# A change to a kernel

A Trainium2 kernel in raw Bass. Each change is traced through the code before it is run; then its result is given, and at the end why.

## The inputs

From the reference program:

~~~python
D_MODEL = 1024
BATCH = 1
SEQ = 256
DEPTH = 2
DEC_BATCH = 8
DEC_SEQ = 4
PAST_LEN = 1024
PAGE_SIZE = 128
C_CONV = 512
CONV_W = 31
N_HEADS = 8
N_KV = 2
HG = N_HEADS // N_KV
HEAD_DIM = 64
CMP_LEN = 32
CMP_STRIDE = 16
CMP_HID = 64
SLC_BLK = 64
N_SEL = 16
WINDOW = 512
ROPE_THETA = 10000.0
WIN_QBLK = 128
SLC_QBLK = 64
D_FF = ((-(-8 * D_MODEL // 3) + 255) // 256) * 256
ALPHA = (2.0 * DEPTH) ** 0.25
BETA = (8.0 * DEPTH) ** -0.25
LN_EPS = 1e-5
MASK_VALUE = -1e30
FORCE_SCORE = 1e4
KV_W = N_KV * HEAD_DIM
SPLIT_SIZES = (C_CONV, C_CONV, N_HEADS * HEAD_DIM, KV_W, KV_W, KV_W, KV_W, KV_W, KV_W, 3 * N_HEADS, D_MODEL, D_MODEL)
D_IN = sum(SPLIT_SIZES)
SCALE = HEAD_DIM ** -0.5
kernel_name = 'hybrid_conformer_nsa_decode_step'
~~~

The reference program's inputs, by name, type and shape:

~~~text
x_prompt: float32 [1, 256, 1024]
x_sample: float32 [8, 4, 1024]
cache_cmp_k: float32 [2, 80, 128, 2, 64]
cache_cmp_v: float32 [2, 80, 128, 2, 64]
cache_slc_k: float32 [2, 80, 128, 2, 64]
cache_slc_v: float32 [2, 80, 128, 2, 64]
state_win_k: float32 [2, 8, 512, 2, 64]
state_win_v: float32 [2, 8, 512, 2, 64]
state_conv: float32 [2, 8, 30, 512]
page_table: int32 [8, 8]
w_in: float32 [2, 1024, 4376]
cmp_pe_k: float32 [2, 32, 64]
cmp_w1_k: float32 [2, 32, 64, 64]
cmp_w2_k: float32 [2, 64, 64]
cmp_pe_v: float32 [2, 32, 64]
cmp_w1_v: float32 [2, 32, 64, 64]
cmp_w2_v: float32 [2, 64, 64]
conv_w: float32 [2, 31, 512]
conv_b: float32 [2, 512]
conv_ln_g: float32 [2, 512]
conv_ln_b: float32 [2, 512]
w_conv_out: float32 [2, 512, 1024]
w_attn_out: float32 [2, 512, 1024]
w_o: float32 [2, 1024, 1024]
ln1_g: float32 [2, 1024]
ln1_b: float32 [2, 1024]
w_gate: float32 [2, 1024, 2816]
w_up: float32 [2, 1024, 2816]
w_down: float32 [2, 2816, 1024]
ln2_g: float32 [2, 1024]
ln2_b: float32 [2, 1024]
~~~

## The kernel

This version passes the check below. Parts that the changes do not touch are left out, as marked.

~~~python
from contextlib import ExitStack
import numpy as np
import concourse.bass as bass
from concourse import mybir
F32 = mybir.dt.float32
F32R = mybir.dt.float32r
I32 = mybir.dt.int32
ALU = mybir.AluOpType
ACT = mybir.ActivationFunctionType
AX = mybir.AxisListType.X
P = 128
DEPTH, D_MODEL, SEQ, DEC_B, DEC_T = 2, 1024, 256, 8, 4
TOK = SEQ + DEC_B * DEC_T
NEW = DEC_B * DEC_T
PAST, PAGE, POOL = 1024, 128, 80
C_CONV, CONV_W = 512, 31
N_HEADS, N_KV, HD = 8, 2, 64
HG = N_HEADS // N_KV
CMP_LEN, STRIDE, SLC_BLK, WINDOW = 32, 16, 64, 512
D_FF = 2816
ALPHA = (2.0 * DEPTH) ** 0.25
EPS = 1e-5
SCALE = HD ** -0.5
MASKED = -1e30
GELU_C = 0.7978845608028654
KD = D_MODEL // P
KC = C_CONV // P
KF = D_FF // P
NCMP_P = (SEQ - CMP_LEN) // STRIDE + 1
NCMP_S = (PAST + DEC_T - CMP_LEN) // STRIDE + 1
PAGES = PAST // PAGE
HALF = SEQ // P
TAIL = CONV_W - 1
CH_IN = 8 + 6 + 4 + 16
CH_MIX = KD
CH_WO = KD
CH_GU = 2 * KF
CH_DOWN = KF
CHUNKS = CH_IN + CH_MIX + CH_WO + CH_GU + CH_DOWN
O_MIX = CH_IN
O_WO = O_MIX + 2 * KD
O_GU = O_WO + KD
O_DOWN = O_GU + 2 * KF
OUTS = O_DOWN + KD
SLOTS = 3
PAIRS = 3
AHEAD = SLOTS + PAIRS
EARLY = 18
FIRST_GU = CH_IN + CH_MIX + CH_WO
LEAD = EARLY + PAIRS
PG_SLOTS = 3
SMALL = {}
_at = 0
for _n, _w in [("conv_w", KC * CONV_W), ("conv_b", KC), ("cg", KC), ("cb", KC), ("g1", KD), ("b1", KD), ("g2", KD),
               ("b2", KD), ("nsa", KD * 24), ("pek", 16), ("pev", 16)]:
    SMALL[_n] = slice(_at, _at + _w)
    _at += _w
N_SMALL = _at
CONST = {}
_at = 0
for _n, _w in [("ident", P), ("turn", P), ("mean_d", P), ("mean_c", P), ("group", P), ("cos", TOK), ("sin", TOK),
               ("causal", 2 * P), ("cmp_mask", HALF * 16), ("seen", HALF), ("new_mask", 2 * NEW), ("win_mask", 4),
               ("head", 8), ("spread", 2 * P), ("own_kv", 2), ("block", 14), ("masked", 14)]:
    CONST[_n] = slice(_at, _at + _w)
    _at += _w
N_CONST = _at
JOBS = [("g", 0)] + [("u", n) for n in range(4)] + [("g", 1)] + [("u", n) for n in range(4, 8)]
FILLS = {("g", 0): (2, 2, 1), ("g", 1): (1, 1, 1), ("u", 6): (0, 0, 1), ("u", 7): (0, 0, 1)}
C_WIN, C_NW, C_CMP, C_NS, C_SLC, C_END = 0, 512, 544, 608, 640, 1664
def make_constants():
    c = np.zeros((P, N_CONST), np.float32)
    r = np.arange(P)
    c[:, CONST["ident"]] = np.eye(P)
    turn = np.zeros((P, P))
    for m in range(P):
        turn[m + 32 if m % 64 < 32 else m - 32, m] = -1.0 if m % 64 < 32 else 1.0
    c[:, CONST["turn"]] = turn
    c[:, CONST["mean_d"]] = 1.0 / D_MODEL
    c[:, CONST["mean_c"]] = 1.0 / C_CONV
    c[:, CONST["group"]] = (r[:, None] // 16 == r[None, :] // 16)[:, :]
    c[:, CONST["group"]] = (r[:, None] // 16 == r[None, :] // 16) & (r[:, None] % 4 == r[None, :] % 4)
    pos = np.concatenate([np.arange(SEQ), np.tile(PAST + np.arange(DEC_T), DEC_B)]).astype(np.float32)
    inv = np.float32(10000.0) ** (-np.arange(HD // 2, dtype=np.float32) / np.float32(HD // 2))
    ang = (pos[None, :] * inv[r % 32][:, None]).astype(np.float32)
    c[:, CONST["cos"]] = np.cos(ang)
    c[:, CONST["sin"]] = np.sin(ang)
    c[:, CONST["causal"]][:, P:] = np.where(r[None, :] <= r[:, None], 0.0, MASKED)
    ends = np.arange(16) * STRIDE + CMP_LEN - 1
    for t in range(HALF):
        ok = (ends[None, :] <= (t * P + r)[:, None]) & (np.arange(16) < NCMP_P)[None, :]
        c[:, CONST["cmp_mask"]][:, t * 16:t * 16 + 16] = np.where(ok, 0.0, MASKED)
        c[:, CONST["seen"]][:, t] = ok.any(1)
    for gr in range(2):
        seq, step = gr * 4 + r // 32, r % 4
        k = np.arange(NEW)
        ok = (k[None, :] // 4 == seq[:, None]) & (k[None, :] % 4 <= step[:, None])
        c[:, CONST["new_mask"]][:, gr * NEW:(gr + 1) * NEW] = np.where(ok, 0.0, MASKED)
# ... lines 98 to 106 left out
def decoder_kernel(nc, xT, consts, page_table, weights, small, w1, w2, cmp_pages, slc_pages, win, past_u,
                   yT, kv_out, p_conv_out, s_conv_out, win_out):
    with ExitStack() as ctx:
        def tile(name, *free):
            return ctx.enter_context(nc.sbuf_tensor(name, [P] + list(free), F32))
        class Signal:
            def __init__(self, name, per_layer, unit=1, ahead=True):
                self.ahead = ahead
                self.sem, self.per_layer, self.unit, self.name = ctx.enter_context(nc.semaphore(name)), per_layer, unit, name
                self.count = 0
            def __call__(self, layer, k):
                assert (-self.per_layer if self.ahead else 0) < k <= self.per_layer, (self.name, k)
                return self.sem, layer * (self.per_layer * self.unit) + (self.per_layer * self.ahead + k) * self.unit
            def up(self, instruction):
                self.count += 1
                instruction.then_inc(self.sem, self.unit)
                return self.count
            def begin(self, eng):
                eng.sem_inc(self.sem, self.per_layer * self.unit)
            def end(self):
                assert self.count == self.per_layer, (self.name, self.count, self.per_layer)
        x_hi = ctx.enter_context(nc.sbuf_tensor("x_hi", [P, KD, TOK], F32R))
        x_lo = ctx.enter_context(nc.sbuf_tensor("x_lo", [P, KD, TOK], F32R))
# ... lines 130 to 146 left out
        nsa_hi = ctx.enter_context(nc.sbuf_tensor("nsa_hi", [P, KD, 24], F32R))
        nsa_lo = ctx.enter_context(nc.sbuf_tensor("nsa_lo", [P, KD, 24], F32R))
# ... lines 149 to 158 left out
        KCR, VCR, VSL, VWI, KSL, KWI = range(6)
# ... lines 160 to 187 left out
        w_hi = ctx.enter_context(nc.sbuf_tensor("w_hi", [P, PAIRS, 8, P], F32R))
        w_lo = ctx.enter_context(nc.sbuf_tensor("w_lo", [P, PAIRS, 8, P], F32R))
# ... lines 190 to 193 left out
        table = ctx.enter_context(nc.sbuf_tensor("table", [1, DEC_B * PAGES], I32))
        bank = [ctx.enter_context(nc.psum_tensor("proj%d" % i, [P, 512], F32)) for i in range(2)]
        ps_s = ctx.enter_context(nc.psum_tensor("ps_s", [P, 2, 512], F32))
        ps_w = ctx.enter_context(nc.psum_tensor("ps_w", [P, 512], F32))
        ps_t = ctx.enter_context(nc.psum_tensor("ps_t", [P, 2, 512], F32))
        ps_o = ctx.enter_context(nc.psum_tensor("ps_o", [P, 512], F32))
        ps_m = ps_t[:, 0, :]
        ps_g = ps_t[:, 1, :]
        turn_ps = [ps_s[:, 0, :], ps_s[:, 1, :], ps_g] * 2
        stat_ps = [a[:, 0:TOK] for a in (ps_g, ps_m, ps_s[:, 0], ps_s[:, 1], ps_s[:, 0], ps_s[:, 1])]
        def k(name):
            return cst[:, CONST[name]]
        def s(name):
            return sm[:, SMALL[name]]
# ... lines 208 to 211 left out
        def slot_loads(slot, total_, slots):
            return len(range(slot, total_, slots))
# ... lines 214 to 230 left out
        w2_done = Signal("w2_done", 5)
# ... lines 232 to 240 left out
        upv_done = Signal("upv_done", 8)
        out_read = [Signal("out_read%d" % i, OUTS // 2) for i in range(2)]
        ACT_ORDER, DVE_ORDER, POOL_ORDER = 256, 512, 64
        act_order = Signal("act_order", ACT_ORDER)
# ... lines 245 to 303 left out
        x_in = ctx.enter_context(nc.semaphore("x_in"))
        first_hi = ctx.enter_context(nc.semaphore("first_hi"))
        first_lo = ctx.enter_context(nc.semaphore("first_lo"))
        const_in = ctx.enter_context(nc.semaphore("const_in"))
        table_in = ctx.enter_context(nc.semaphore("table_in"))
        zeroed = ctx.enter_context(nc.semaphore("zeroed"))
        carrier_pe = ctx.enter_context(nc.semaphore("carrier_pe"))
        carrier_sp = ctx.enter_context(nc.semaphore("carrier_sp"))
        y_stored = ctx.enter_context(nc.semaphore("y_stored"))
# ... lines 313 to 326 left out
        def before(i, total_, slots):
            if i >= slots:
                return i - slots, 0
            return max(range(i, total_, slots)), 1
        def last_use(j):
            n = j - (CHUNKS - CH_DOWN)
            if n < 0 or (8 * n + 8) % KF == 0:
                return out_done, last_out(j) + 1
            return down_used, n + 1 - sum((8 * m + 8) % KF == 0 for m in range(n))
        def page_user(i):
            return (h_done, i + 1) if i < 4 else (gpv_done, (i - 4) // 2 + 1)
        def layers(eng):
            return eng.Fori(0, DEPTH)
        block = ctx.enter_context(nc.Block())
        @block.sync
        def _(sp):
# ... lines 343 to 347 left out
            def wait_alone(sem, value):
                sp.wait_ge(sem, value)
                sp.sem_inc(carrier_sp, 1)
            def load_chunk(layer, j, source=None):
                slot = j % SLOTS
                user, back = before(j, CHUNKS, SLOTS)
                sp.wait_ge(*lo_ready(layer, user + 1 - back * CHUNKS))
                chunk_in[slot].up(sp.dma_start(wch[:, slot], weights[bass.ds(layer if source is None else source, 1), j].rearrange(
                    "a p (k n) -> p (a k) n", k=8)))
            def load_pages(layer, i, first=0, n=2 * PAGES):
# ... lines 358 to 363 left out
                def load_page(j):
                    page = sp.value_load(table[0:1, bass.ds((i % 4) * 2 * PAGES + j, 1)], min_val=0, max_val=POOL - 1)
                    sp.dma_start(pg[:, slot, bass.ds(j, 1)], source[bass.ds(layer, 1), bass.ds(page, 1)].rearrange(
                        "a b p n -> p (a b) n")).then_inc(pages_in[slot].sem, 16)
# ... lines 368 to 374 left out
            def load_window(layer, gr):
                wait_alone(*gpv_done(layer, gr))
                wait_alone(*win_stored(layer, gr))
                win_in.up(sp.dma_start(wn[:], win[bass.ds(layer, 1), 4 * gr:4 * gr + 4].rearrange("a b p n -> p (a b) n")))
            def load_past(layer):
                wait_alone(*conv_s_ready(layer, 0))
                wait_alone(*conv_stored(layer, 0))
                past_in.up(sp.dma_start(u_s[:], past_u[bass.ds(layer, 1)].rearrange("a p c b t -> p (a c) b t")))
# ... lines 383 to 405 left out
            def body(layer, more):
                for j in range(LEAD, CHUNKS):
# ... lines 408 to 422 left out
                    if more and n == 2 * PAGES:
                        load_window(layer + 1, 0)
                        load_past(layer + 1)
            lead(0, True)
            with sp.Fori(0, DEPTH - 1) as layer:
                body(layer, True)
                lead(layer + 1, False)
            body(DEPTH - 1, False)
# ... lines 431 to 439 left out
        def _(pool):
# ... lines 441 to 451 left out
            def low_part(layer, n):
                pool.wait_ge(*hi_ready(layer, n + 1))
                raw = wch[:, n % SLOTS].rearrange("p k n -> p (k n)")
                hi = w_hi[:, n % PAIRS].rearrange("p k n -> p (k n)")
                lo = w_lo[:, n % PAIRS].rearrange("p k n -> p (k n)")
                for part in range(4):
                    cols = slice(2 * part * P, 2 * (part + 1) * P)
                    last = nc.gpsimd.tensor_tensor(lo[:, cols], raw[:, cols], hi[:, cols].bitcast(F32), ALU.subtract)
                lo_ready.up(last)
# ... lines 461 to 463 left out
            with layers(pool) as layer:
                for n in range(PAIRS, EARLY + PAIRS):
                    low_part(layer, n)
                pool.wait_ge(*out_read[1](layer, KC))
                pool.wait_ge(*small_in(layer, 3))
                out = conv[:, :, SEQ:TOK].rearrange("p c (b t) -> p c b t", b=DEC_B)
                def tap_weight(w):
                    return w.unsqueeze(2).unsqueeze(3).broadcast_to([P, KC, DEC_B, DEC_T])
                def do(i):
                    pool.wait_ge(*pool_order(layer, pool_order.up(i)))
# ... lines 474 to 488 left out
        def _(pe):
# ... lines 490 to 493 left out
            pe.wait_ge(first_lo, KD)
            state = {"out": 0}
            def start_out(layer, o):
                assert o == state["out"]
                state["out"] += 1
                pe.wait_ge(*out_read[o % 2](layer, o // 2))
                return bank[o % 2][:, 0:TOK]
            def project_x(layer, o, j, first):
                ps = start_out(layer, o)
                pe.wait_ge(*lo_ready(layer, j + 1))
                hi, lo = w_hi[:, j % PAIRS], w_lo[:, j % PAIRS]
                for kb in range(KD):
                    if first is not None:
                        pe.wait_ge(*x_lo_ready(layer, first + kb + 1))
                    mm(ps, hi[:, kb], x_hi[:, kb], start=kb == 0, stop=False)
                    mm(ps, lo[:, kb], x_hi[:, kb], start=False, stop=False)
                    last = mm(ps, hi[:, kb], x_lo[:, kb], start=False, stop=kb == KD - 1)
                out_done.up(last)
            def down(layer, n):
                ps = start_out(layer, O_DOWN + n)
                for kb in range(KF):
                    if n == 0:
# ... lines 516 to 520 left out
                    hi, lo = w_hi[:, j % PAIRS, blk % 8], w_lo[:, j % PAIRS, blk % 8]
                    mm(ps, hi, hid_hi[:, kb], start=kb == 0, stop=False)
                    mm(ps, lo, hid_hi[:, kb], start=False, stop=False)
                    last = mm(ps, hi, hid_lo[:, kb], start=False, stop=kb == KF - 1)
                    if blk % 8 == 7 and kb < KF - 1:
                        down_used.up(last)
                out_done.up(last)
            def branch_out(layer, n):
                src_hi, src_lo = (conv_hi, conv_lo) if n < KD else (attn_hi, attn_lo)
                ps = start_out(layer, O_MIX + n)
                j = CH_IN + n // 2
                pe.wait_ge(*lo_ready(layer, j + 1))
                for kb in range(4):
                    if n == KD and kb in (0, 3):
                        pe.wait_ge(*attn_lo_ready(layer, 1 + kb // 3))
                    hi, lo = w_hi[:, j % PAIRS, 4 * (n % 2) + kb], w_lo[:, j % PAIRS, 4 * (n % 2) + kb]
                    mm(ps, hi, src_hi[:, kb], start=kb == 0, stop=False)
                    mm(ps, lo, src_hi[:, kb], start=False, stop=False)
                    last = mm(ps, hi, src_lo[:, kb], start=False, stop=kb == 3)
                out_done.up(last)
            def fill(layer):
                o = state["out"]
                if o < CH_IN:
                    project_x(layer, o, o, None)
                else:
                    if o == O_MIX:
                        pe.wait_ge(*conv_lo_ready(layer, 1))
                    branch_out(layer, o - O_MIX)
            def statistics(layer, n, source, mean, ready):
                ps = stat_ps[stat_done.count]
                for kb in range(n):
                    ready(kb)
                    last = mm(ps, mean, source[:, kb], start=kb == 0, stop=kb == n - 1)
                stat_done.up(last)
            def compress(layer, i):
                if i == 4:
                    pe.wait_ge(*xc_ready(layer, 1))
                    pe.wait_ge(*hs_ready(layer, 4))
                    for c in range(2):
                        for sp_ in range(8):
                            last = mm(ps_w[:, 32 * c:32 * c + 32], w1_sb[:, c, sp_], xc[:, c, sp_], start=sp_ == 0, stop=sp_ == 7)
                else:
                    slot = i % PG_SLOTS
                    pe.wait_ge(*pages_in[slot](layer, i // PG_SLOTS + 1))
                    if i < 2:
                        pe.wait_ge(*upt_ready(layer, 0))
                        pe.wait_ge(*us_read(layer, 0))
                    else:
                        pe.wait_ge(*hs_ready(layer, i - 1))
                    ps = (ps_t[:, 0], ps_w)[i % 2]
                    for c in range(2):
                        for sp_ in range(8):
                            moving = pg[:, slot, :, c * P + sp_ * 16:c * P + sp_ * 16 + 16]
                            last = mm(ps[:, 256 * c:256 * c + 256], w1_sb[:, c, sp_], moving, start=sp_ == 0, stop=sp_ == 7)
                h_done.up(last)
            def second(layer, i):
                pe.wait_ge(*hg_ready(layer, i + 1))
                pe.wait_ge(*cmp_ready(layer, i))
                g = hg[0:64, i % 2]
                pe.wait_ge(*gates_read(layer, 1))
                pe.sem_inc(carrier_pe, 1)
                if i == 4:
                    hk = g[:, 0].rearrange("e g b n -> e (g b n)")
                    hv = g[:, 1].rearrange("e g b n -> e (g b n)")
                    for gg in range(2):
                        mm(ps_o[64 * gg:64 * gg + 64, 0:16], w2_sb[0:64, 0], hk[:, 16 * gg:16 * gg + 16], start=True, stop=True)
                    last = mm(ps_o[0:32, 64:128], hv[:, 0:32], w2_sb[0:64, 1], start=True, stop=True)
                else:
                    for gg in range(2):
                        mm(ps_o[64 * gg:64 * gg + 64, 0:P], w2_sb[0:64, 0], g[:, 0, gg], start=True, stop=True)
                    for b in range(2):
                        for gg in range(2):
                            last = mm(ps_o[0:64, P + (2 * b + gg) * 64:P + (2 * b + gg) * 64 + 64], g[:, 1, gg, b],
                                      w2_sb[0:64, 1], start=True, stop=True)
                w2_done.up(last)
            def unit_scores(layer, u):
                c, t = divmod(u, HALF)
                n = P * (t + 1)
                if u % 4:
                    pe.wait_ge(*us_read(layer, u))
                else:
                    pe.wait_ge(*gpt_act(layer, u // 4 + 1))
                    pe.wait_ge(*gpt_dve(layer, u // 4 + 1))
                for g in range(2):
                    rows = slice(64 * g, 64 * g + 64)
                    toks = slice(t * P, t * P + P)
                    mm(ps_s[:, g, 0:n], q_rot[rows, c, toks], kv[rows, KSL, 0:n], start=True, stop=True)
                    mm(ps_s[:, g, 256:256 + n], q_rot[rows, c, toks], kv[rows, KWI, 0:n], start=True, stop=True)
                us_done.up(mm(ps_w[:, 0:32], q_raw[:, c, toks], kp_cmp[:, 0:32], start=True, stop=True))
            def unit_probs(u):
                base = (u % 2) * 1056
                return res[:, base:base + 1024].rearrange("p (a n) -> p a n", a=4), res[:, base + 1024:base + 1056]
            def unit_transpose(layer, u):
                t = u % HALF
                pr, pc = unit_probs(u)
                pe.wait_ge(*up_ready(layer, u + 1))
                if u % 4:
                    pe.wait_ge(*uo_ready(layer, u))
                else:
                    pe.wait_ge(*go_ready(layer, u // 4 + 1))
                for a in range(4):
                    for kt in range(t + 1):
                        at = (2 * a + kt) * P
                        pe.transpose(ps_t[:, at // 512, at % 512:at % 512 + P], pr[:, a, kt * P:kt * P + P], k("ident"))
                ut_done.up(pe.transpose(ps_o[0:32, P:2 * P], pc, k("ident")))
            def unit_values(layer, u):
                t = u % HALF
                pe.wait_ge(*upt_ready(layer, u + 1))
                mm(ps_o[:, 0:P], vp_cmp[0:32], sq[0:32, 1024:1024 + P], start=True, stop=False, skip_group_check=True)
                for g in range(2):
                    for br in range(2):
                        for kt in range(t + 1):
                            at = ((2 * g + br) * 2 + kt) * P
                            last = mm(ps_o[64 * g:64 * g + 64, 0:P], v_tok[:, br, kt, 64 * g:64 * g + 64], sq[:, at:at + P],
                                      start=False, stop=br == 1 and kt == t, skip_group_check=True)
                upv_done.up(last)
            def pages_of(gr, b):
                return (4 + 2 * gr + b // 2) % PG_SLOTS, (b % 2) * PAGES
            def group_scores(layer, gr):
                pe.wait_ge(*cmp_ready(layer, 5))
                if gr == 0:
                    pe.wait_ge(*sd_ready(layer, 1))
                else:
                    pe.wait_ge(*us_read(layer, 4))
                    pe.wait_ge(*upt_ready(layer, 4))
                for b in range(4):
                    mm(ps_m[32 * b:32 * b + 32, 32:32 + NCMP_S], qs_raw[:, 4 * gr + b], k_cmp[:, 4 * gr + b, 0:NCMP_S],
                       start=True, stop=True)
                qn = qs_rot[:, 4 * gr:4 * gr + 4].rearrange("p b g h t -> p (b g h t)")
                mm(ps_m[:, 0:32], qn, kv[:, KWI, SEQ:TOK], start=True, stop=True)
                gm_done.up(mm(ps_m[:, 96:128], qn, kv[:, KSL, SEQ:TOK], start=True, stop=True))
                for b in range(4):
                    if b % 2 == 0:
                        i = 4 + 2 * gr + b // 2
                        pe.wait_ge(*pages_in[i % PG_SLOTS](layer, i // PG_SLOTS + 1))
                    slot, first = pages_of(gr, b)
                    for h in range(2):
                        mm(ps_s[32 * b:32 * b + 32, h, :], qs_rot[:, 4 * gr + b], pg[:, slot, first + 4 * h:first + 4 * h + 4, 0:P],
                           start=True, stop=True)
                pe.wait_ge(*win_in(layer, gr + 1))
                for b in range(4):
                    last = mm(ps_w[32 * b:32 * b + 32, :], qs_rot[:, 4 * gr + b], wn[:, b, 0:WINDOW], start=True, stop=True)
                gs_done.up(last)
            def group_sum(layer, gr):
                pe.wait_ge(*gimp(layer, gr + 1))
                if gr == 0:
                    pe.wait_ge(*spread_read(layer, 1))
                gsum_done.up(mm(ps_g[:, 0:14], k("group"), imp[:, 1, 0:14], start=True, stop=True))
            def group_transpose(layer, gr):
                pe.wait_ge(*gp_ready(layer, gr + 1))
                for i in range(8):
                    pe.transpose(ps_s[:, i // 4, (i % 4) * P:(i % 4) * P + P], res[:, C_SLC + i * P:C_SLC + i * P + P], k("ident"))
                for j in range(4):
                    pe.transpose(ps_w[:, j * P:j * P + P], res[:, C_WIN + j:C_WIN + WINDOW:4], k("ident"))
                gt_done.up(pe.transpose(ps_m[:, 0:P], res[:, C_NW:C_NW + P], k("ident")))
            def group_values(layer, gr):
                pe.wait_ge(*gpt_act(layer, gr + 1))
                pe.wait_ge(*gpt_dve(layer, gr + 1))
                if gr:
                    pe.wait_ge(*uo_ready(layer, 4))
                for i in range(13):
                    for b in range(4):
                        slot, first = pages_of(gr, b)
                        if i < 8:
                            v = pg[:, slot, first + i, P:2 * P]
                        elif i < 12:
                            v = wn[:, b, WINDOW + (i - 8) * P:WINDOW + (i - 8) * P + P]
                        else:
                            v = v_misc[:, 4 * gr + b]
                        last = mm(ps_o[32 * b:32 * b + 32, 0:P], sq[:, i * P + 32 * b:i * P + 32 * b + 32], v, start=i == 0, stop=i == 12)
                gpv_done.up(last)
            def group_turn(layer, gr):
                pe.wait_ge(*gcopy_ready(layer, gr + 1))
                gout_turned.up(pe.transpose(ps_o[:, P:2 * P], group_rows, k("ident")))
            with layers(pe) as layer:
                state["out"] = 0
                for o in range(8):
                    project_x(layer, o, o, -KD if o == 0 else None)
                pe.wait_ge(*nsa_ready(layer, 1))
                pe.wait_ge(*uo_ready(layer, 0))
                for kb in range(KD):
                    dst = ps_o[0:24, 0:TOK]
                    mm(dst, nsa_hi[:, kb], x_hi[:, kb], start=kb == 0, stop=False)
                    mm(dst, nsa_lo[:, kb], x_hi[:, kb], start=False, stop=False)
# ... lines 705 to 720 left out
                compress(layer, 1)
                second(layer, 0)
                compress(layer, 2)
                second(layer, 1)
                for i in range(6):
                    if i == 0:
                        pe.wait_ge(*out_read[0](layer, 9))
                        pe.wait_ge(*out_read[1](layer, 9))
                    if i == 2:
                        pe.wait_ge(*bias_ready(layer, 1))
                    if i >= 3:
                        pe.wait_ge(*roped(layer, i - 2))
                    src = k_raw[:, i] if i < 2 else q_raw[:, i - 2]
                    turned.up(mm(turn_ps[i][:, 0:TOK], k("turn"), src, start=True, stop=True))
                pe.wait_ge(*roped(layer, 4))
                for br, src in enumerate((VSL, VWI)):
# ... lines 737 to 742 left out
                compress(layer, 3)
                second(layer, 2)
                fill(layer)
                second(layer, 3)
                compress(layer, 4)
                pe.wait_ge(*conv_ready(layer, 1))
                pe.wait_ge(*conv_s_ready(layer, 1))
                pe.wait_ge(*roped(layer, 6))
                statistics(layer, KC, conv, k("mean_c"), lambda kb: None)
                second(layer, 4)
                fill(layer)
                statistics(layer, KC, sqv, k("mean_c"), lambda kb: pe.wait_ge(*squared(layer, kb // 2 + 1)))
                pe.wait_ge(*centered(layer, 2))
                for gr in range(2):
                    last = mm(ps_g[:, 24 * gr:24 * gr + 24], k("spread")[P - NEW:, gr * P:gr * P + P], gates[P - NEW:, 2], start=True, stop=True)
                spread_done.up(last)
                pe.wait_ge(*qs_ready(layer, 1))
                steps = {"g": (group_scores, group_transpose, group_values), "u": (unit_scores, unit_transpose, unit_values)}
                group_scores(layer, 0)
                for at, (kind, n) in enumerate(JOBS):
                    fills = FILLS.get((kind, n), (0, 1, 1))
                    for _f in range(fills[0]):
                        fill(layer)
                    if kind == "g":
                        group_sum(layer, n)
                    for _f in range(fills[1]):
                        fill(layer)
                    if kind == "u" and n % 4 == 0:
                        group_turn(layer, n // 4)
                    steps[kind][1](layer, n)
                    if at + 1 < len(JOBS):
                        next_kind, m = JOBS[at + 1]
                        steps[next_kind][0](layer, m)
                    for _f in range(fills[2]):
                        fill(layer)
                    steps[kind][2](layer, n)
                for n in range(KD):
                    branch_out(layer, KD + n)
                for which in range(2):
                    if which == 0:
                        for n in range(KD):
                            project_x(layer, O_WO + n, CH_IN + CH_MIX + n, 0 if n == 0 else None)
                        first = O_WO
                    else:
                        for n in range(2 * KF):
                            project_x(layer, O_GU + n, CH_IN + CH_MIX + CH_WO + n, KD if n == 0 else None)
                        for n in range(KD):
                            down(layer, n)
                        first = O_DOWN
                    def summed(kb):
                        pe.wait_ge(*out_read[(first + kb) % 2](layer, (first + kb) // 2 + 1))
                    statistics(layer, KD, resv, k("mean_d"), summed)
                    statistics(layer, KD, sqv, k("mean_d"), lambda kb: pe.wait_ge(*squared(layer, 3 + 4 * which + kb // 2)))
            for sig in (out_done, down_used, gates_turned, gout_turned, gates_done, turned, v_turned, bias_done, h_done, w2_done, stat_done, spread_done, gm_done, gs_done,
                        gsum_done, gt_done, gpv_done, us_done, ut_done, upv_done):
                sig.end()
        @block.scalar
        def _(act):
            owned = (act_order, conv_hi_ready, attn_hi_ready, hid_hi_ready, gates_act, hi_ready, bias_half, x_hi_ready, gates_read, xc_ready, v_ready, h1_ready, hsq_ready, hth_ready, cmp_ready, squared, sd_ready,
                     swish_ready, gexp1, gwin_ready, gexp2, gpt_act, uexp, upt_ready, ax_ready, x_ready, ffn_tanh)
            for sig in owned + (out_read[0], out_read[1], kv_stored, conv_stored, win_stored):
                sig.begin(act)
            act.wait_ge(x_in, 16)
            now = {}
            for c in range(KD):
                nc.scalar.activation(x_hi[:, c], resv[:, c], ACT.Copy).then_inc(first_hi, 1)
            def high_part(layer, n):
                user, back = before(n, CHUNKS, PAIRS)
                act.wait_ge(*chunk_in[n % SLOTS](layer, n // SLOTS + 1))
                signal, count = last_use(user)
                act.wait_ge(*signal(layer, count - back * signal.per_layer))
                hi_ready.up(nc.scalar.activation(w_hi[:, n % PAIRS].rearrange("p k n -> p (k n)"),
                                                 wch[:, n % SLOTS].rearrange("p k n -> p (k n)"), ACT.Copy))
            def do(out, in_, func, sig=None, wait=True, **kw):
                i = nc.scalar.activation(out, in_, func, **kw)
                sig = sig or act_order
                n = sig.up(i)
                if wait:
                    act.wait_ge(*sig(now["layer"], n))
            def read_out(o, out, func, wait=False, **kw):
                act.wait_ge(*out_done(now["layer"], o + 1))
                i = nc.scalar.activation(out, bank[o % 2][:, 0:TOK], func, **kw)
                i.then_inc(out_read[o % 2].sem, 1)
            def h1_copy(layer, i):
                act.wait_ge(*h_done(layer, i + 1))
                act.wait_ge(*hs_ready(layer, i - 1))
                if i == 4:
                    do(h1[0:64, 0].rearrange("e a b c n -> e (a b c n)")[:, 0:64], ps_w[64:128, 0:64], ACT.Copy, h1_ready)
                    return
                ps = (ps_t[:, 0], ps_w)[i % 2]
                for g in range(2):
                    src = ps[64:128, :].rearrange("e (c m n) -> e c m n", c=2, n=16)[:, :, :, 8 * g:8 * g + 8]
                    dst = h1[0:64, i % 2, :, g, :, 0:64].rearrange("e c b (j n) -> e c b j n", n=8)
                    src = src.rearrange("e c (b j) n -> e c b j n", b=2)
                    for c in range(2):
                        do(dst[:, c], src[:, c], ACT.Copy, h1_ready if g and c else None, wait=g and c)
            def gelu_act(layer, i):
                n = 64 if i == 4 else 512
                hsf = hs[0:64].rearrange("e a b c n -> e (a b c n)")[:, 0:n]
                gf = gel[0:64].rearrange("e a b c n -> e (a b c n)")[:, 0:n]
                act.wait_ge(*hs_ready(layer, i + 1))
                do(gf, hsf, ACT.Square, hsq_ready)
                act.wait_ge(*hin_ready(layer, i + 1))
                do(gf, gf, ACT.Tanh, hth_ready, scale=GELU_C)
            def second_out(layer, i):
                act.wait_ge(*w2_done(layer, i + 1))
                if i == 4:
                    act.wait_ge(*us_done(layer, 0))
                    act.wait_ge(*upv_done(layer, 0))
                    for g in range(2):
                        do(kp_cmp[64 * g:64 * g + 64, 16 * g:16 * g + 16], ps_o[64 * g:64 * g + 64, 0:16], ACT.Copy, scale=0.5, wait=False)
                    do(vp_cmp[0:32].rearrange("p (g d) -> p g d", g=2)[:, 0], ps_o[0:32, 64:128], ACT.Copy,
                       scale=k("own_kv")[0:32, 0:1])
                    do(vp_cmp[0:32].rearrange("p (g d) -> p g d", g=2)[:, 1], ps_o[0:32, 64:128], ACT.Copy,
                       scale=k("own_kv")[0:32, 1:2])
                    do(vp_cmp[0:32], vp_cmp[0:32], ACT.Copy, cmp_ready, scale=0.5)
                    return
                b = 2 * i
                do(k_cmp[:, b:b + 2], ps_o[:, 0:P].rearrange("p (b n) -> p b n", b=2), ACT.Copy, scale=0.5, wait=False)
                v = ps_o[0:64, P:3 * P].rearrange("p (b n) -> p b n", b=2)
                do(v_misc[32:64, b:b + 2], v[0:32], ACT.Copy, scale=0.5, wait=False)
                do(v_misc[64:95, b:b + 2], v[32:63], ACT.Copy, cmp_ready, scale=0.5)
            def norm_sd_squares(layer, which, source, n):
                for part in range(n // 2):
                    cols = slice(2 * part * TOK, 2 * (part + 1) * TOK)
                    act.wait_ge(*centered(layer, (4 * which - 2 if which else 0) + part + 1))
                    do(sq[:, cols], source[:, cols], ACT.Square, squared, wait=False)
            def norm_sd_root(layer, which):
                act.wait_ge(*stat_done(layer, 2 * which + 2))
                do(rstd, stat_ps[2 * which + 1], ACT.Sqrt, sd_ready, bias=eps[:, 0:1])
            def unit_act(layer, u, part):
# ... lines 874 to 883 left out
                else:
# ... lines 885 to 891 left out
                    do(dst, src, ACT.Copy, wait=False)
                    do(sq[0:32, 1024:1024 + P], ps_o[0:32, P:2 * P], ACT.Copy, upt_ready)
            def group_act(layer, gr, part):
                if part == 0:
# ... lines 896 to 915 left out
            with layers(act) as layer:
                now["layer"] = layer
                between = iter(range(EARLY, O_MIX + KD))
                def fill_out():
                    o = next(between)
                    if o >= O_MIX:
                        if o % 2:
                            high_part(layer, CH_IN + (o - O_MIX) // 2 + PAIRS)
                        return
                    dst = gate_a[:, o - 18] if o < 26 else gate_b[:, o - 26]
                    read_out(o, dst, ACT.Tanh, scale=0.5)
                    high_part(layer, o + PAIRS)
                def chunk_read(o):
                    high_part(layer, o + PAIRS)
                for n in range(KC):
                    if n >= 2:
                        act.wait_ge(*out_read[1](layer, n - 1))
                    read_out(2 * n, sig_u[:, n % 2], ACT.Tanh, scale=0.5)
                    chunk_read(2 * n)
                    chunk_read(2 * n + 1)
                act.wait_ge(*gates_done(layer, 1))
                do(gates_f[0:24], ps_o[0:24, 0:TOK], ACT.Tanh, gates_act, scale=0.5)
                act.wait_ge(*kv_stored(layer, 0))
                for o, dst in zip(range(8, 18), [kv[:, KCR], kv[:, VCR], k_raw[:, 0], kv[:, VSL], k_raw[:, 1], kv[:, VWI]]
# ... lines 940 to 952 left out
                second_out(layer, 0)
                act.wait_ge(*out_read[0](layer, 5))
                act.wait_ge(*out_read[1](layer, 5))
                for c in range(2):
                    for g in range(2):
# ... lines 958 to 992 left out
                def window_out(gr):
                    act.wait_ge(*win_in(layer, gr + 1))
                    act.dma_start(win_out[bass.ds(layer, 1), 4 * gr:4 * gr + 4].rearrange("a b p n -> p (a b) n"), wn[:]).then_inc(win_stored.sem, 16)
# ... lines 996 to 1001 left out
                for at, (kind, n) in enumerate(JOBS):
                    fills = FILLS.get((kind, n), (0, 1, 1))
                    for _f in range(fills[1]):
                        fill_out()
# ... lines 1006 to 1026 left out
                for which in range(2):
# ... lines 1028 to 1037 left out
                    else:
                        for i in range(KF):
                            act.wait_ge(*out_done(layer, O_GU + 2 * i + 1))
                            if i >= 2:
                                act.wait_ge(*out_read[0](layer, O_GU // 2 + i - 1))
                            do(act_t[:, i % 2], bank[0][:, 0:TOK], ACT.Tanh, ffn_tanh, wait=False, scale=0.5)
                            high_part(layer, FIRST_GU + 2 * i + PAIRS)
                            high_part(layer, FIRST_GU + 2 * i + PAIRS + 1)
                            act.wait_ge(*out_read[1](layer, O_GU // 2 + i + 1))
                            do(hid_hi[:, i], act_g[:, i % 2], ACT.Copy, hid_hi_ready, wait=False)
                            if i == 2:
# ... lines 1049 to 1065 left out
                    act.wait_ge(*x_ready(layer, KD * which + KD))
                    do(x_hi[:, KD - 1], resv[:, KD - 1], ACT.Copy, x_hi_ready, wait=True)
                high_part(layer + 1, 2)
                act.sem_inc(act_order.sem, ACT_ORDER - act_order.count)
# ... lines 1070 to 1073 left out
        def _(dve):
# ... lines 1075 to 1083 left out
            now = {}
            def do(i, sig=None, wait=True):
                sig = sig or dve_order
                n = sig.up(i)
                if wait:
                    dve.wait_ge(*sig(now["layer"], n))
            def read_out(o, i, wait=True):
                i.then_inc(out_read[o % 2].sem, 1)
                if wait:
                    dve.wait_ge(*out_read[o % 2](now["layer"], o // 2 + 1))
            def convolve(n):
                for _ in range(n):
# ... lines 1096 to 1107 left out
            def compress_dve(layer, i, fill=0):
# ... lines 1109 to 1121 left out
                else:
                    ps = (ps_t[:, 0], ps_w)[i % 2]
                    for c in range(2):
                        for g in range(2):
                            src = ps[0:64, 256 * c:256 * c + 256].rearrange("e (m n) -> e m n", n=16)[:, :, 8 * g:8 * g + 8]
                            do(v.scalar_tensor_tensor(
                                out=hs[0:64, c, g].rearrange("e b (j n) -> e (b j) n", n=8), in0=src, scalar=h_bias[0:64, c:c + 1],
# ... lines 1129 to 1148 left out
            def center(layer, which, source, n):
                dve.wait_ge(*stat_done(layer, 2 * which + 1))
                ps = stat_ps[2 * which]
                for part in range(n // 2):
                    two = source[:, 2 * part:2 * part + 2]
                    do(v.tensor_tensor(two, two, ps.unsqueeze(1).broadcast_to([P, 2, TOK]), ALU.subtract), centered, wait=False)
                dve.wait_ge(*centered(layer, centered.count))
            def normalise(layer, which, source, n):
                dve.wait_ge(*sd_ready(layer, which + 1))
                do(v.reciprocal(rstd, rstd))
                for part in range(n // 2):
                    two = source[:, 2 * part:2 * part + 2]
                    do(v.tensor_tensor(two, two, rstd.unsqueeze(1).broadcast_to([P, 2, TOK]), ALU.mult), normed, wait=False)
# ... lines 1162 to 1196 left out
            def unit_out(layer, u):
                c, t = divmod(u, HALF)
                dve.wait_ge(*upv_done(layer, u + 1))
                do(v.tensor_copy(attn[:, c, t * P:t * P + P], ps_o[:, 0:P]), uo_ready)
            def group_first(layer, gr):
                dve.wait_ge(*gm_done(layer, gr + 1))
                dve.wait_ge(*ut_done(layer, 4 * gr))
                cmpv = res[:, C_CMP:C_CMP + NCMP_S]
                nmask = k("new_mask")[:, gr * NEW:(gr + 1) * NEW]
                do(v.tensor_scalar(cmpv, ps_m[:, 32:32 + NCMP_S], SCALE, None, ALU.mult), wait=False)
                do(v.memset(res[:, C_CMP + NCMP_S:C_NS], 0.0), wait=False)
                do(v.scalar_tensor_tensor(out=res[:, C_NW:C_CMP], in0=ps_m[:, 0:32], scalar=SCALE, in1=nmask, op0=ALU.mult, op1=ALU.add), wait=False)
                do(v.scalar_tensor_tensor(out=res[:, C_NS:C_SLC], in0=ps_m[:, 96:128], scalar=SCALE, in1=nmask, op0=ALU.mult, op1=ALU.add))
                do(v.tensor_reduce(share[:, 0:1], cmpv, AX, ALU.max))
                do(v.tensor_scalar(top[:, 0:1], share[:, 0:1], -1.0, None, ALU.mult), gneg1)
# ... lines 1212 to 1214 left out
                def every4(first):
                    return res[:, C_CMP + first:C_CMP + first + 53:4]
# ... lines 1217 to 1236 left out
            def group_second(layer, gr):
                dve.wait_ge(*gexp2(layer, gr + 1))
                do(v.reciprocal(total[:, 1:3], total[:, 1:3]))
                do(v.tensor_tensor(share[:, 1:3], total[:, 1:3], gates_s[:, gr, 1:3], ALU.mult))
                do(v.tensor_scalar(res[:, C_NS:C_END], res[:, C_NS:C_END], share[:, 1:2], None, ALU.mult))
                do(v.tensor_scalar(res[:, C_WIN:C_CMP], res[:, C_WIN:C_CMP], share[:, 2:3], None, ALU.mult), gp_ready)
            def group_third(layer, gr):
                dve.wait_ge(*gt_done(layer, gr + 1))
                dve.wait_ge(*upv_done(layer, 4 * gr))
                do(v.tensor_copy(sq[:, 1024:1536], ps_w[:, :]), wait=False)
                do(v.tensor_copy(sq[:, 1536:1664], ps_m[:, 0:P]), gpt_dve)
            def group_copy(layer, gr):
                dve.wait_ge(*gpv_done(layer, gr + 1))
                do(v.tensor_copy(group_rows, ps_o[:, 0:P]), gcopy_ready)
            def group_out(layer, gr):
                if gr == 0:
                    dve.wait_ge(*conv_stored(layer, 2))
                dve.wait_ge(*gout_turned(layer, gr + 1))
                for g in range(2):
                    rows = slice(64 * g, 64 * g + 64)
                    src = ps_o[rows, P:2 * P].rearrange("p (b g h t) -> p g b h t", b=4, g=2, h=HG)[:, g]
                    first = SEQ + 16 * gr
                    dst = attn[rows, :, first:first + 16].rearrange("p h (b t) -> p b h t", b=4)
                    do(v.tensor_copy(dst, src), go_ready if g else None)
            with layers(dve) as layer:
# ... lines 1262 to 1265 left out
                def take_u(c):
                    dve.wait_ge(*out_read[0](layer, c + 1))
                    su = sig_u[:, c % 2]
                    do(v.tensor_scalar(su, su, 0.5, 0.5, ALU.mult, ALU.add))
                    o = 2 * c + 1
                    dve.wait_ge(*out_done(layer, o + 1))
                    do(v.tensor_tensor(u_p[:, c, TAIL:TAIL + SEQ], bank[1][:, 0:SEQ], su[:, 0:SEQ], ALU.mult), wait=False)
                    read_out(o, v.tensor_tensor(u_s[:, c, :, TAIL:], bank[1][:, SEQ:TOK].rearrange("p (b t) -> p b t", b=DEC_B),
                                                su[:, SEQ:TOK].rearrange("p (b t) -> p b t", b=DEC_B), ALU.mult))
                now["taps"] = iter([(c, tap) for c0 in (0, 2) for tap in range(CONV_W) for c in (c0, c0 + 1)])
# ... lines 1276 to 1299 left out
                for i in range(6):
# ... lines 1301 to 1303 left out
                    do(v.tensor_tensor(rope_t, turn_ps[i][:, 0:TOK], k("sin"), ALU.mult), wait=False)
                    do(v.tensor_tensor(dst, src, k("cos"), ALU.mult))
                    do(v.tensor_tensor(dst, dst, rope_t, ALU.add), roped)
                compress_dve(layer, 2, fill=12)
                compress_dve(layer, 3, fill=12)
                convolve(8)
                for gg in range(2):
                    rows = slice(64 * gg, 64 * gg + 64)
                    for src, dst in ((q_raw, qs_raw), (q_rot, qs_rot)):
                        for hh in range(HG):
                            i = v.tensor_copy(dst[rows, :, gg, hh], src[rows, hh, SEQ:TOK].rearrange("p (b t) -> p b t", b=DEC_B))
                            do(i, qs_ready if gg and dst is qs_rot and hh == HG - 1 else None, wait=False)
                compress_dve(layer, 4)
                center(layer, 0, conv, KC)
# ... lines 1318 to 1324 left out
                def merge(n):
                    gate = (gate_a[:, n] if n < KD else gate_b[:, n - KD])
                    o = O_MIX + n
                    dve.wait_ge(*out_done(layer, o + 1))
                    read_out(o, v.scalar_tensor_tensor(out=gate, in0=gate, scalar=1.0, in1=bank[o % 2][:, 0:TOK],
                                                       op0=ALU.add, op1=ALU.mult))
                def fill_out():
                    o = next(outs)
                    if o >= O_MIX:
                        merge(o - O_MIX)
                def low_attention(i, blocks):
                    dve.wait_ge(*attn_hi_ready(layer, i + 1))
                    do(v.tensor_tensor(attn_lo[:, blocks], attn[:, blocks], attn_hi[:, blocks].bitcast(F32), ALU.subtract), attn_lo_ready)
# ... lines 1338 to 1344 left out
                for at, (kind, n) in enumerate(JOBS):
# ... lines 1346 to 1348 left out
                    if at == 0:
                        dve.wait_ge(*conv_stored(layer, 2))
                        dve.wait_ge(*conv_hi_ready(layer, 1))
                        do(v.tensor_tensor(conv_lo[:].rearrange("p k t -> p (k t)"), swish,
                                           conv_hi[:].rearrange("p k t -> p (k t)").bitcast(F32), ALU.subtract), conv_lo_ready)
                    fills = FILLS.get((kind, n), (0, 1, 1))
                    for _f in range(fills[0] + fills[1]):
                        fill_out()
# ... lines 1357 to 1370 left out
                def low_features(c, n, source):
                    dve.wait_ge(*x_hi_ready(layer, n + 1))
                    do(v.tensor_tensor(x_lo[:, c], source[:, c], x_hi[:, c].bitcast(F32), ALU.subtract), x_lo_ready, wait=False)
# ... lines 1374 to 1379 left out
                def low_hidden(i):
                    dve.wait_ge(*hid_hi_ready(layer, i + 1))
                    do(v.tensor_tensor(hid_lo[:, i], act_g[:, i % 2], hid_hi[:, i].bitcast(F32), ALU.subtract), hid_lo_ready)
                for which in range(2):
                    if which == 1:
                        for i in range(KF):
                            o = O_GU + 2 * i
                            dve.wait_ge(*ffn_tanh(layer, i + 1))
                            read_out(o, v.scalar_tensor_tensor(out=act_g[:, i % 2], in0=act_t[:, i % 2], scalar=1.0, in1=bank[0][:, 0:TOK],
                                                               op0=ALU.add, op1=ALU.mult))
                            dve.wait_ge(*out_done(layer, o + 2))
                            read_out(o + 1, v.tensor_tensor(act_g[:, i % 2], act_g[:, i % 2], bank[1][:, 0:TOK], ALU.mult))
                            if i:
                                low_hidden(i - 1)
# ... lines 1394 to 1396 left out
                    for n in range(KD):
                        o = first + n
                        dve.wait_ge(*out_done(layer, o + 1))
                        read_out(o, v.scalar_tensor_tensor(out=resv[:, n], in0=bank[o % 2][:, 0:TOK], scalar=0.5, in1=resv[:, n],
                                                           op0=ALU.mult, op1=ALU.add), wait=False)
                    center(layer, 1 + which, resv, KD)
# ... lines 1403 to 1414 left out
    def blocks(w):
        return w.reshape(w.shape[0] // P, P, w.shape[1] // P, P).transpose(0, 2, 1, 3)
# ... lines 1417 to 1433 left out
        def cols(v):
            return v.reshape(-1, P).T
        def halves(w):
            return w.reshape(2, 8, 2, HD, -1).transpose(2, 3, 1, 0, 4).reshape(P, -1)
# ... lines 1438 to 1444 left out
    def cmp_layout(c):
        return c.reshape(DEPTH, POOL, 8, 8, 2, 2, HD).transpose(0, 1, 4, 6, 3, 5, 2).reshape(DEPTH, POOL, P, P)
# ... lines 1447 to 1457 left out
_OUTS = {"yT": (P, KD, TOK), "kv_out": (DEPTH, P, 6, TOK), "p_conv_out": (DEPTH, P, KC, TAIL),
# ... lines 1459 to 1473 left out
def kernel(**inputs):
    import concourse.bacc as bacc
    from concourse.bass_utils import run_bass_kernel_spmd
    arrays = _arrange(inputs)
    nc = bacc.Bacc("TRN2", target_bir_lowering=False, num_devices=1)
    args = {n: nc.dram_tensor(n + "_in", a.shape, mybir.dt.from_np(a.dtype), kind="ExternalInput").ap() for n, a in arrays.items()}
    outs = {n: nc.dram_tensor(n, shape, F32, kind="ExternalOutput").ap() for n, shape in _OUTS.items()}
    decoder_kernel(nc, **args, **outs)
    r = run_bass_kernel_spmd(nc, [{n + "_in": a for n, a in arrays.items()}], core_ids=[0])
    return _restore({n: np.asarray(r.results[0][n]) for n in _OUTS})
~~~

## The check

Each version is built for the chip and then run in the instruction-level simulator with its race detector on. The run must end, and the outputs must be finite and agree with the reference within bounds. A version can fail by a data race, a semaphore race, a deadlock, NaN or inf, wrong values, a read of memory that it has not written, or a refusal by the build. The simulator fills memory that was never written with NaN and refuses most reads of bytes that still belong to an earlier tile. The race detector takes semaphore waits and drains, with what follows from them, as order. Queue order serves between TensorE's matmuls and transposes, except in the row-tile case below; on another engine it does not order a compute instruction's write after an earlier compute instruction's read, whatever the distance. It also counts as data races, when nothing orders them, two engines on one PSUM bank and 32-partition quadrant, reads included; two matmuls from different row tiles of one tiling mode into one bank and quadrant; and two Pool instructions in which different Q7 cores both read or both write the same 16 partitions, the cores being counted from each operand's start partition. A wait on an engine's compute instruction covers its earlier compute instructions. Most reads of SBUF or PSUM bytes last written under another tensor's name are refused, padding included.

## Change 1, to the kernel above

~~~diff
--- before.py
+++ after.py
@@ -64,6 +64,7 @@
     CONST[_n] = slice(_at, _at + _w)
     _at += _w
 N_CONST = _at
+STEADY = {("second", 0): 20, ("second", 3): 16, ("g", 1): 28, ("u", 5): 15, ("u", 6): 9, ("u", 7): 20, "norm": 24}
 JOBS = [("g", 0)] + [("u", n) for n in range(4)] + [("g", 1)] + [("u", n) for n in range(4, 8)]
 FILLS = {("g", 0): (2, 2, 1), ("g", 1): (1, 1, 1), ("u", 6): (0, 0, 1), ("u", 7): (0, 0, 1)}
 C_WIN, C_NW, C_CMP, C_NS, C_SLC, C_END = 0, 512, 544, 608, 640, 1664
@@ -552,6 +553,9 @@
                     ready(kb)
                     last = mm(ps, mean, source[:, kb], start=kb == 0, stop=kb == n - 1)
                 stat_done.up(last)
+            def keep_busy(n):
+                for _ in range(n):
+                    mm(ps_o[:, 384:512], k("mean_d"), k("cos")[:, 0:P], start=True, stop=True)
             def compress(layer, i):
                 if i == 4:
                     pe.wait_ge(*xc_ready(layer, 1))
@@ -574,6 +578,7 @@
                             last = mm(ps[:, 256 * c:256 * c + 256], w1_sb[:, c, sp_], moving, start=sp_ == 0, stop=sp_ == 7)
                 h_done.up(last)
             def second(layer, i):
+                keep_busy(STEADY.get(("second", i), 0))
                 pe.wait_ge(*hg_ready(layer, i + 1))
                 pe.wait_ge(*cmp_ready(layer, i))
                 g = hg[0:64, i % 2]
@@ -612,6 +617,7 @@
                 return res[:, base:base + 1024].rearrange("p (a n) -> p a n", a=4), res[:, base + 1024:base + 1056]
             def unit_transpose(layer, u):
                 t = u % HALF
+                keep_busy(STEADY.get(("u", u), 0))
                 pr, pc = unit_probs(u)
                 pe.wait_ge(*up_ready(layer, u + 1))
                 if u % 4:
@@ -667,6 +673,7 @@
                     pe.wait_ge(*spread_read(layer, 1))
                 gsum_done.up(mm(ps_g[:, 0:14], k("group"), imp[:, 1, 0:14], start=True, stop=True))
             def group_transpose(layer, gr):
+                keep_busy(STEADY.get(("g", gr), 0))
                 pe.wait_ge(*gp_ready(layer, gr + 1))
                 for i in range(8):
                     pe.transpose(ps_s[:, i // 4, (i % 4) * P:(i % 4) * P + P], res[:, C_SLC + i * P:C_SLC + i * P + P], k("ident"))
@@ -793,6 +800,7 @@
                         pe.wait_ge(*out_read[(first + kb) % 2](layer, (first + kb) // 2 + 1))
                     statistics(layer, KD, resv, k("mean_d"), summed)
                     statistics(layer, KD, sqv, k("mean_d"), lambda kb: pe.wait_ge(*squared(layer, 3 + 4 * which + kb // 2)))
+                    keep_busy(STEADY["norm"])
             for sig in (out_done, down_used, gates_turned, gout_turned, gates_done, turned, v_turned, bias_done, h_done, w2_done, stat_done, spread_done, gm_done, gs_done,
                         gsum_done, gt_done, gpv_done, us_done, ut_done, upv_done):
                 sig.end()
~~~

### Trace

1. Hunks in order.
- `STEADY`: a table of repeat counts, no memory.
- `keep_busy(n)`: n matmuls into `ps_o[:, 384:512]`, all 128 partitions, operands `k("mean_d")` and `k("cos")[:, 0:P]`, `start=True, stop=True`, no wait, no increment.
- `second`: 20 fillers before i=0, 16 before i=3, ahead of its waits.
- `unit_transpose`: 15, 9, 20 fillers for u=5, 6, 7, ahead of its waits.
- `group_transpose`: 28 fillers for gr=1.
- After the second `statistics` of each `which`: 24 fillers.

2. Are the operands legal? Both are fp32 slices of `cst` in SBUF, [128,128] each (`cos` is TOK=288 wide). The output is 128 fp32 columns ending at column 512, inside one bank. `cst` is written by the constants load. The first filler comes at `second(layer, 0)`; the TensorE wait on `const_in` is in lines left out. No semaphore count changes, so every `sig.end()` holds.

3. What is the unit of conflict? `ps_o` is [P, 512] fp32, 2 KiB per partition, one whole bank. The Trainium skill, "PSUM — Partial Sum Buffer", states that two engines on one bank and quadrant collide even at disjoint columns. Each filler covers all four quadrants, so it must be ordered against every ScalarE or VectorE read of `ps_o`, whatever the columns.

4. `second(0)`, 20 fillers. The earlier reader is ScalarE: `do(gates_f[0:24], ps_o[0:24, 0:TOK], ACT.Tanh, gates_act, ...)`. The fillers sit ahead of `hg_ready(layer, 1)` and `gates_read(layer, 1)`. Just before them, `compress(layer, 1)` waits only on `pages_in`, `upt_ready(layer, 0)` and `us_read(layer, 0)`, the last two of which are previous-layer counts. Lines 705 to 720 are left out and may order the tanh read, so this site stays open.

5. `second(3)`, 16 fillers. The order is `compress(3)`, `second(2)`, `fill`, `second(3)`. `second(2)` ends in `w2_done.up`, count 3. ScalarE `second_out(layer, 2)` waits `w2_done(layer, 3)`, reads `ps_o[:, 0:P]` and `ps_o[0:64, P:3 * P]`, then raises `cmp_ready` to 3. The line that orders TensorE after those reads is `pe.wait_ge(*cmp_ready(layer, i))` with i=3, and the fillers now come before it.

6. Does the `fill` in between cover the reads? With `state["out"]` at 18 (FILLS and the two early fills give 2+5+3+12+2 = 24 outputs, 18 to 41), it waits `out_read[0](layer, 9)`, already met before the turns, and `lo_ready(layer, 19)`. Chunk 18 is n = 15 + PAIRS, prepared during the early outputs, well before `second_out(2)` can start. Neither wait follows from ScalarE's reads, so the fillers and those reads are unordered on the `ps_o` bank.

7. `group_transpose(1)`, 28 fillers. At at=4 (u=3), `group_scores(1)` waits `upt_ready(layer, 4)`, which covers ScalarE's read of `ps_o[0:32, P:2 * P]`. `unit_values(3)` then raises `upv_done` to 4, and VectorE `unit_out(3)` reads `ps_o[:, 0:P]`. Before the fillers TensorE runs a fill (o=30), `group_sum(1)` with `gimp(layer, 2)`, and a fill (o=31). If `unit_out(3)` precedes the `gimp` increment on VectorE, that wait covers it; the VectorE job loop order is left out, so this stays open.

8. `unit_transpose(5)`, 15 fillers. JOBS index 7, fills (0,1,1). `unit_values(4)` raises `upv_done` to 5 and `unit_out(4)` reads `ps_o[:, 0:P]`. The guard `uo_ready(layer, 5)` comes after the fillers. The fill count is 18+2+5+8+3+2 = 38, so o=38 = O_MIX+4. It waits `out_read[0](layer, 19)`, the merge of output 36, issued at fills[1] of u=4 and so ahead of `unit_out(4)`, and `lo_ready`. That leaves it uncovered.

9. u=6 and u=7 have fills (0,0,1). Between `unit_values(5)` raising `upv_done` to 6 and the 9 fillers there is no TensorE wait at all. `unit_out(5)` waits only `upv_done(layer, 6)` and reads `ps_o[:, 0:P]` on all quadrants while the fillers write the same bank. `uo_ready(layer, 6)` follows too late. The same holds for u=7 against `unit_out(6)`. These two rest on printed lines alone and hold on every schedule.

10. "norm", 24 fillers. The waits on `out_read` of the residual reads come from VectorE after `unit_out(7)` and `group_out`, and `squared` covers ScalarE's earlier reads. The next writer waits `uo_ready(layer, 0)` and is on TensorE in queue order. This site is ordered.

11. Do the `start=True` fillers break an open group? They clear the written-bits of the whole bank. Every `ps_o` group (`unit_values`, `group_values`, the gate matmuls) opens and closes within its own block, and no filler lands inside one. Columns 384:512 are read by nobody in the printed lines, so the values are unaffected.

12. Weighing. The build, the counts and the values hold. The bank conflict on `ps_o` is possible at `second(0)`, follows from the printed lines at `second(3)` against `second_out(2)`, and is certain at u=6 and u=7 against `unit_out`. The forecast is a data race, a PSUM bank conflict between TensorE fillers and ScalarE or VectorE reads, met in layer 0.

Verdict before the run: it fails with a data race (chance of passing: 3 in 100).

### Result

The version failed with a data race.

~~~text
PsumBankConflict: PSUM bank conflict (core 0): Activation READ(ps_o) and the earlier PE WRITE(ps_o) both use PSUM bank 7, partitions 0-31, and nothing orders them: the earlier instruction is PE instruction #629 and engine Activation is only synchronized with PE instructions through #589.
Prior Instruction I-5764 :  PE Matmult out=[dt.float32@ps_o_set+384:[[512, 128], [1, 128]]] in=[dt.float32@cst_set+640:[[1868, 128], [1, 128]], dt.float32@cst_set+256:[[1868, 128], [1, 128]]] start_tensor_calc=True stop_tensor_calc=True tile_size=(128, 128) tile_position=(0, 0) 
Current Instruction I-9732 : ACT Activation wait:S[w2_done]>=R[Activation_tmp_9666] out=[dt.float32@k_cmp_set+256:[[512, 128], [1, 128]]] in=[dt.float32@ps_o_set:[[512, 128], [1, 128]], 0, 0.5, 0] func=ActivationFunctionType.Copy  update:S[act_order]++1
~~~

## Trying a fix

Steps 5 and 6 found it. `k_cmp_set+256` is `b = 4`, so ACT I-9732 is `second_out(layer, 2)`; PE #629 is a `second(3)` filler, past #589. Each site needs its `ps_o` reader's wait first; step 9's `unit_transpose` shares the slip, and step 7's site stayed open.

~~~diff
--- before.py
+++ after.py
@@ -579,10 +579,10 @@
                 h_done.up(last)
             def second(layer, i):
-                keep_busy(STEADY.get(("second", i), 0))
-                pe.wait_ge(*hg_ready(layer, i + 1))
                 pe.wait_ge(*cmp_ready(layer, i))
                 g = hg[0:64, i % 2]
                 pe.wait_ge(*gates_read(layer, 1))
                 pe.sem_inc(carrier_pe, 1)
+                keep_busy(STEADY.get(("second", i), 0))
+                pe.wait_ge(*hg_ready(layer, i + 1))
                 if i == 4:
                     hk = g[:, 0].rearrange("e g b n -> e (g b n)")
@@ -618,11 +618,11 @@
             def unit_transpose(layer, u):
                 t = u % HALF
-                keep_busy(STEADY.get(("u", u), 0))
                 pr, pc = unit_probs(u)
-                pe.wait_ge(*up_ready(layer, u + 1))
                 if u % 4:
                     pe.wait_ge(*uo_ready(layer, u))
                 else:
                     pe.wait_ge(*go_ready(layer, u // 4 + 1))
+                keep_busy(STEADY.get(("u", u), 0))
+                pe.wait_ge(*up_ready(layer, u + 1))
                 for a in range(4):
                     for kt in range(t + 1):
@@ -674,4 +674,6 @@
                 gsum_done.up(mm(ps_g[:, 0:14], k("group"), imp[:, 1, 0:14], start=True, stop=True))
             def group_transpose(layer, gr):
+                if gr:
+                    pe.wait_ge(*uo_ready(layer, 4))
                 keep_busy(STEADY.get(("g", gr), 0))
                 pe.wait_ge(*gp_ready(layer, gr + 1))
~~~

The fillers now follow `cmp_ready` and `gates_read`, `uo_ready`, or `uo_ready(layer, 4)`, and still precede `hg_ready`, `up_ready` and `gp_ready`. No signal count changes. The two reorderings only swap waits that all had to pass. The new wait in `group_transpose` could deadlock only if VectorE ran `unit_out(3)` after `group_third(1)`, which is unlikely. A left-out VectorE reader of `ps_o` before `second(0)` is the other risk. Chance of passing: 85 in 100.

The patched version passed the check.

The run confirms that the patch removes the reported conflict and that the new wait in `group_transpose` does not deadlock; the hunks were not tested apart, and the patched version was not run on a chip. It cures the fault with real order, at the cost of fillers during the guarded `ps_o` reads. Calling the deadlock order "unlikely" guessed at left-out VectorE lines. "Only" was too narrow: `unit_out(3)` placed after any VectorE wait for TensorE work that follows `group_transpose(1)` would deadlock as well.

## Why change 1 failed

The rule is in the Trainium skill, "PSUM — Partial Sum Buffer": two engines on one bank and quadrant collide even at disjoint columns. Before the change `pe.wait_ge(*cmp_ready(layer, i))` stood ahead of every `ps_o` write in `second` and kept TensorE off the bank during these reads.

By the skill page a chip is harmed whenever the accesses overlap in time: status 1004 and wrong read data (not run).

The trace in hindsight. Steps 3, 5 and 6 decided it and hold.

Step 7 is false in "a fill (o=30)" and "a fill (o=31)". Before the second group job, 2 + 5 + 8 = 15 fills cover outputs 18 to 32, so these are o=33 and o=34.

Step 6's timing of chunk 18 rested on left-out lines; the message confirms the missing order. Step 8's placing of `unit_out(4)` and step 10's VectorE order also rested on left-out lines. Step 4's doubt is likely settled, since the failing run passed `second(0)` in layer 0 without a report. The sites of steps 7 to 9 were not reported; the patched version guards them, so their conflicts as first written stay untested.

To carry over. When filler matmuls are added ahead of a TensorE block's waits, list every ScalarE and VectorE access to the target PSUM bank in the quadrants that the fillers write, whatever its columns, and find the wait that orders each against the fillers. Unused columns of a bank are not free space while another engine reads or writes that bank in the same quadrant.
